# A change to a kernel

A Trainium2 kernel in Tile. Each change is traced through the code before it is run; then its result is given, and at the end why.

## The inputs

From the reference program:

~~~python
D_MODEL = 1024
BATCH = 1
SEQ = 256
DEPTH = 2
CTX_LEN = 256
GRID_W = 64
A_HEADS = 4
A_HEAD_DIM = 64
A_WIDTH = A_HEADS * 2 * A_HEAD_DIM
G_HEADS = 4
G_KEY_DIM = 128
G_VAL_DIM = 128
G_QK_WIDTH = G_HEADS * G_KEY_DIM
G_V_WIDTH = G_HEADS * G_VAL_DIM
CONV_K = 5
CHUNK = 64
N_EXPERTS = 16
N_GROUPS = 4
EXPERTS_PER_GROUP = N_EXPERTS // N_GROUPS
TOP_K = 2
GROUP_SCORE_TOPK = 2
D_EXPERT = 512
MOE_BLOCK = 256
Q_BLOCK = 128
ROPE_BASE = 10000.0
EPS = 1e-6
IN_SIZES = (A_WIDTH, A_WIDTH, A_WIDTH, 2 * G_QK_WIDTH + G_V_WIDTH, G_V_WIDTH, 2 * G_HEADS, 2 * G_HEADS, 2 * D_MODEL)
IN_OFFSETS = tuple(sum(IN_SIZES[:i + 1]) for i in range(len(IN_SIZES) - 1))
N_IN = sum(IN_SIZES)
kernel_name = 'hybrid_diffattn_gdn_moe_dit'
~~~

The reference program's inputs, by name, type and shape:

~~~text
x: float32 [1, 256, 1024]
c: float32 [1, 1024]
ctx: float32 [1, 256, 1024]
c_ctx: float32 [1024]
mod_w: float32 [2, 1024, 6144]
mod_b: float32 [2, 6144]
w_in: float32 [2, 1024, 5648]
conv_w: float32 [2, 5, 1536]
lam_q1: float32 [2, 64]
lam_k1: float32 [2, 64]
lam_q2: float32 [2, 64]
lam_k2: float32 [2, 64]
subln_g: float32 [2, 128]
a_log: float32 [2, 2, 4]
dt_bias: float32 [2, 2, 4]
onorm_g: float32 [2, 128]
w_pa: float32 [2, 512, 1024]
w_pb: float32 [2, 512, 1024]
w_o: float32 [2, 1024, 1024]
ln1_g: float32 [2, 1024]
ln1_b: float32 [2, 1024]
router_w: float32 [1024, 16]
router_b: float32 [16]
w_exp1: float32 [2, 16, 1024, 512]
w_exp3: float32 [2, 16, 1024, 512]
w_exp2: float32 [2, 16, 512, 1024]
ln2_g: float32 [2, 1024]
ln2_b: float32 [2, 1024]
~~~

## The kernel

This version passes the check below. Parts that the changes do not touch are left out, as marked.

~~~python
import math
from collections import deque
from contextlib import ExitStack
import numpy as np
import concourse.bass as bass
import concourse.tile as tile
from concourse import mybir
from concourse._compat import with_exitstack
F32 = mybir.dt.float32
F32R = mybir.dt.float32r
BF = mybir.dt.bfloat16
I32 = mybir.dt.int32
AF = mybir.ActivationFunctionType
OP = mybir.AluOpType
# ... lines 15 to 17 left out
D = 1024
NTOK = 512
SEQ_LAT = 256
EPS = 1e-6
ALPHA = 4.0 ** 0.25
NEXP = 16
CAP = 128
BIG = 1.0e30
# ... lines 26 to 31 stand in the diff
    blk = {}
    blk["ident"] = (r == c)
    blk["perm"] = (r == (c ^ 16))
# ... lines 35 to 38 left out
    a, half, fr = (p // 32) % 2, (p // 16) % 2, p % 16
# ... lines 40 to 48 left out
    blk["capP"] = np.concatenate([np.where(c >= r, 0, -BIG), np.where(c <= r, 0, -BIG)], 1)
    blk["lev"] = np.concatenate([(r // (2 * b) == c // (2 * b)) & ((r // b) % 2 == 0) & ((c // b) % 2 == 1)
                                 for b in (16, 32, 64)], 1)
    q = p % 32
    blk["sel2"] = (q[:, None] == np.arange(2)[None, :])
# ... lines 54 to 59 stand in the diff
        n += v.shape[1]
# ... lines 61 to 67 stand in the diff
    names = [chr(97 + i) for i in range(len(dims))]
    return ap.rearrange(f"p ({' '.join(names)}) -> p {' '.join(names)}",
                        **{k: d for k, d in zip(names[:-1], dims[:-1])})
def bc(ap, n):
    return ap[:, :, None].to_broadcast([128, ap.shape[1], n])
def width(ap):
    return math.prod(ap.shape[1:])
# ... lines 75 to 77 left out
    def v(self, *dims, o=0):
        return shaped(self.tile[:, o:o + math.prod(dims)], dims)
    def r(self, *dims, o=0):
        return self.v(*dims, o=o).bitcast(F32R)
class Event:
    def __init__(self, name=""):
        self.on, self.name = False, name
# ... lines 85 to 96 left out
class Scheduler:
# ... lines 98 to 100 left out
        self.slots = {}
        self.limit, self.count = {}, {}
# ... lines 103 to 110 left out
        self.slots[kind] = [list(range(n)), width_]
# ... lines 112 to 123 left out
    def give(self, b):
        self.slots[b.kind][0].append(b.k)
        self.count[b.cls] -= 1
    def spans(self, ap):
        name = ap.tensor.name
        key = self.phys.get(name, name)
        size = 2 if ap.dtype == BF else 4
        dims = ap.ap
# ... lines 132 to 156 left out
        key, a, b = self.spans(ap)
# ... lines 158 to 164 left out
    def rec(self, opts, outs, ins, nbytes=0):
        if self.cur is None:
            opts[0][2]()
            return
        self.cur.q.append(Op(opts, outs, ins, nbytes))
# ... lines 170 to 174 left out
    def free(self, *bufs):
        for b in bufs:
            self.then(lambda b=b: self.give(b))
    def set(self, ev):
        def f():
            ev.on = True
        self.then(f)
    def spawn(self, gen, prio, name=""):
        s = Strand(gen, prio, name)
        self.strands.append(s)
        return s
# ... lines 186 to 279 left out
def tile_kernel(ctx, tc, x_in, c_in, ctx_in, cctx_in, mod_w, mod_b, w_in, conv_w, lam_q1, lam_k1, lam_q2,
# ... lines 281 to 283 left out
    V, S, G, PE = nc.vector, nc.scalar, nc.gpsimd, nc.tensor
    ctx.enter_context(tc.manual_schedule())
    sb = ctx.enter_context(tc.tile_pool(name="sb", bufs=1))
    pp = ctx.enter_context(tc.tile_pool(name="pp", bufs=1, space=PSUM))
    dp = ctx.enter_context(tc.tile_pool(name="dp", bufs=1, space=DRAM))
    h_dram = dp.tile([NTOK, D], F32, name="h_dram")
    y_dram = dp.tile([2 * NTOK, D], F32, name="y_dram")
    x_dram = dp.tile([SEQ_LAT, D], F32, name="x_dram")
# ... lines 292 to 298 left out
        return sb.tile([128, sizes[kind]], F32, name=f"{kind}{k}", tag=f"{kind}{k}", bufs=1)
    SC = Scheduler(make)
# ... lines 301 to 305 left out
    def in_psum(ap):
        return SC.phys.get(ap.tensor.name, "")[:1] == ("bank",)
    def aps(*xs):
        return [x for x in xs if x is not None and not isinstance(x, (int, float))]
    def mm(o, a, b, start, stop):
        n = width(b)
        t = n / 2400 if b.dtype == BF or (b.dtype == F32R and n >= 256) else n / 600
        SC.rec([("PE", max(t, 0.03) + 0.003,
                 lambda: PE.matmul(o, a, b, start=start, stop=stop, skip_group_check=True))], [o], [a, b])
    def mm3(o, a, b, start, stop):
        mm(o, a[0], b[0], start, False)
        mm(o, a[0], b[1], False, False)
        mm(o, a[1], b[0], False, stop)
# ... lines 319 to 321 left out
    def dve(n, ps, r=1.0):
        return 0.065 + n * 0.00104 * (1.0 if ps else r) + (0.06 if ps else 0.0)
    def act(o, a, f=AF.Copy, bias=0.0, scale=1.0, accum_out=None):
        if f == AF.Copy and (not isinstance(bias, float) or not isinstance(scale, float)):
            f = AF.Identity
        k = {} if accum_out is None else {"accum_out": accum_out}
        SC.rec([("ACT", 0.19 + width(o) * 0.00084, lambda: S.activation(o, a, f, bias=bias, scale=scale, **k))],
               aps(o, accum_out), aps(a, bias, scale))
    def cpy(o, a):
        SC.rec([("ACT", 0.19 + width(o) * 0.00084, lambda: S.activation(o, a, AF.Copy, bias=0.0, scale=1.0)),
                ("DVE", dve(width(o), in_psum(a), 0.5), lambda: V.tensor_copy(o, a))], [o], [a])
    def tt(o, a, b, op, e="DVE"):
        opts = [("DVE", dve(width(o), in_psum(a) or in_psum(b)), lambda: V.tensor_tensor(out=o, in0=a, in1=b, op=op)),
                ("POOL", 0.1 + width(o) * 0.00218, lambda: G.tensor_tensor(out=o, in0=a, in1=b, op=op))]
        SC.rec({"DVE": opts[:1], "POOL": opts[1:], "ANY": opts}[e], [o], [a, b])
    def ts(o, a, s1, op0, s2=None, op1=None):
        if op1 is None:
            f = lambda: V.tensor_scalar(o, a, s1, None, op0=op0)
# ... lines 340 to 345 stand in the diff
                 lambda: V.scalar_tensor_tensor(o, a, s, b, op0=op0, op1=op1, **k))],
               aps(o, accum_out), aps(a, s, b))
    def vcopy(o, a):
        SC.rec([("DVE", dve(width(o), in_psum(a), 0.5), lambda: V.tensor_copy(o, a))], [o], [a])
    def vset(o, x, e="DVE"):
# ... lines 351 to 353 left out
        SC.rec([("DVE", dve(width(a), in_psum(a)), lambda: V.tensor_reduce(out=o, in_=a, axis=AX.X, op=op, **k))],
               [o], [a])
    def recip(o, a):
        SC.rec([("DVE", dve(width(o), False), lambda: V.reciprocal(o, a))], [o], [a])
    def dma(o, a, q="SP"):
        eng = {"SP": nc.sync, "POOL": G, "ACT": S}[q]
        SC.rec([(q, 1.0 if q == "POOL" else 0.1, lambda: eng.dma_start(o, a))], [o], [a],
               nbytes=4 * math.prod(o.shape))
    def dram(t, off, ap):
        return bass.AP(tensor=t.tensor, offset=t.offset + off, ap=ap)
    def split(h, lo, a):
        cpy(h, a)
        tt(lo, a, h.bitcast(F32), OP.subtract)
    def rsqrt(y, a, scale, z):
        ts(a, a, scale, OP.mult, EPS, OP.add)
        ts(y.bitcast(I32), a.bitcast(I32), 1, OP.arith_shift_right)
        ts(y.bitcast(I32), y.bitcast(I32), -1.0, OP.mult, float(0x5F3759DF), OP.add)
        for _ in range(3):
# ... lines 372 to 378 stand in the diff
            a = xs[:, i * 512:(i + 1) * 512]
            o = s6[:, i, :]
# ... lines 381 to 403 stand in the diff
    lev = shaped(K["lev"], (3, 128))
    capP = shaped(K["capP"], (2, 128))
    ones = sb.tile([128, 128], F32, name="ones")
    V.memset(ones, 1.0)
    ones_bf = sb.tile([128, 128], BF, name="ones_bf")
    V.memset(ones_bf, 1.0)
    modc = sb.tile([128, 2, 2, 8, 2], F32, name="modc")
    csil = sb.tile([128, 8, 32], F32, name="csil")
    rw = sb.tile([128, 8, 32], F32, name="rw")
    V.memset(rw, 0.0)
    rb = sb.tile([128, 16], F32, name="rb")
    lncols = sb.tile([128, 16], F32, name="lncols")
    stream = []
# ... lines 417 to 510 stand in the diff
    for key in mod_order:
        mod_ev[key] = Event(f"mod{key}")
    def start():
        cr = yield "t5"
# ... lines 515 to 521 left out
        act(th, b0, AF.Tanh, scale=0.5)
        ts(th, th, 0.5, OP.mult, 0.5, OP.add)
# ... lines 524 to 529 stand in the diff
        vset(zt.v(512), 0.0)
# ... lines 531 to 549 stand in the diff
            kind, half = i // 2, i % 2
            if kind < 2:
                bk = b.v(4, 2)
                for j in range(4):
                    mm(bk[:, j, :], part[:, j * 128:(j + 1) * 128], K["sel2"], True, False)
                    mm(bk[:, j, :], br[:, j * 128:(j + 1) * 128], ones[0:1, 0:2], False, True)
                ts(modc[:, l, kind, half * 4:half * 4 + 4, :], bk, float(kind), OP.add)
            else:
                bk = b.v(512)
# ... lines 559 to 572 left out
        Y = Layer()
        Y.l, Y.last = l, l == 1
        Y.n0 = 256 if l else 0
        Y.ntk = 512 - Y.n0
        Y.tiles = (2, 3) if l else (0, 1, 2, 3)
        Y.streams = (0,) if l else (0, 1)
        Y.x_ev = [Event(f"x{t}") for t in range(4)]
        Y.h_ev = [Event("h_ctx"), Event("h_lat")]
# ... lines 581 to 589 left out
        Y.x = yield ("page", "page")
# ... lines 591 to 593 left out
    def vectors(Y):
# ... lines 595 to 597 left out
        cb2 = yield "tiny"
        Y.vec, Y.cols = vb, (cb_, cb2)
# ... lines 600 to 603 left out
        for i, t in enumerate((lam_q1, lam_k1, lam_q2, lam_k2)):
            dma(vv[:, 128 + 64 * i:192 + 64 * i], dram(t, l * 64, [[0, 128], [1, 64]]), "POOL")
        dma(vv[:, 384:392], dram(a_log, l * 8, [[0, 128], [1, 8]]), "POOL")
        dma(vv[:, 392:400], dram(dt_bias, l * 8, [[0, 128], [1, 8]]), "POOL")
        tr(b.v(62), vv[:62, 0:128], ident[:62, :62])
# ... lines 609 to 615 stand in the diff
            return cb_.v(32)[:, i:i + 1] if i < 32 else cb2.v(32)[:, i - 32:i - 31]
        Y.cw = cw
        Y.sub_c, Y.on_c = cb2.v(32)[:, 28:29], cb2.v(32)[:, 29:30]
# ... lines 619 to 623 left out
        Y.nlam = vv[:, 402:403]
        tt(Y.nlam, lam[:, 1:2], lam[:, 0:1], OP.subtract)
        ts(Y.nlam, Y.nlam, -lam_init, OP.add)
        Y.nega = vv[:, 404:412]
        act(Y.nega, vv[:, 384:392], AF.Exp)
        ts(Y.nega, Y.nega, -1.0, OP.mult)
        Y.dtb = vv[:, 392:400]
        SC.set(Y.vec_ev)
# ... lines 632 to 640 stand in the diff
            for s in range(2):
                tt(sc[:, :, s], modc[:, 1, 1, :, s], lncols[:, 8:16], OP.mult)
                tt(modc[:, 1, 0, :, s], modc[:, 1, 0, :, s], sc[:, :, s], OP.add)
                tt(modc[:, 1, 1, :, s], modc[:, 1, 1, :, s], lncols[:, 0:8], OP.mult)
            SC.free(w)
        SC.set(Y.hpages_ev)
    def make_h(Y, seg):
        yield Y.hpages_ev
        l, s = Y.l, 1 - seg
# ... lines 650 to 664 stand in the diff
            SC.free(tmp)
        SC.set(Y.h_ev[seg])
        if l == 1:
            for i in (2 * seg, 2 * seg + 1):
                yield Y.prev.comb_ev[i]
# ... lines 670 to 684 stand in the diff
        Y.ktok, Y.vtok = Y.ktb.v(4, 4, 128), Y.vtb.v(4, 4, 128)
        Y.gv = Y.gb.v(16, 32)
        Y.rn = Y.gv[:, 12:14, 0:16].rearrange("p k (t h) -> p k t h", t=4)
        Y.sqb = yield "bank"
        Y.sqs = Y.sqb.v(2, 4, 4)
        SC.set(Y.gdn_ev)
    def conv_worker(Y, jobs):
        l = Y.l
        yield Y.gdn_ev
        yield Y.vec_ev
# ... lines 695 to 734 stand in the diff
        for hd in range(4):
            yield Y.conv_ev[part, hd]
        w, w2 = yield ("tiny", "tiny")
        o = 8 if Y.last and part == 0 else 0
        sq, z = w.v(16)[:, o:], w2.v(16)[:, o:]
        vcopy(sq, Y.sqs[:, 1 - part].rearrange("p a b -> p (a b)")[:, o:])
# ... lines 741 to 747 stand in the diff
        for hd in range(4):
            b = yield "bank"
# ... lines 750 to 755 left out
            for t in range(4):
                tr(b.v(4, 128)[:, t, :], kh[:, t, :])
# ... lines 758 to 763 stand in the diff
        yield Y.vec_ev
# ... lines 765 to 771 stand in the diff
        SC.free(b)
        b = yield "bank"
# ... lines 774 to 776 left out
        gv = Y.gv
        def g8(i):
            return shaped(gv[:, i, :], (4, 8))
        X, U, Z2, Z3, SP, BETA, GC, EGC, GT, EGL, KD_, NBE = (g8(i) for i in range(12))
        Y.KB, Y.BETA, Y.GC, Y.EGC, Y.EGL, Y.KD, Y.NBE = X, BETA, GC, EGC, EGL, KD_, NBE
# ... lines 782 to 788 left out
        act(U, U, AF.Exp, scale=-1.0)
# ... lines 790 to 803 left out
        bk = b.v(64)
# ... lines 805 to 826 left out
        for hd in range(4):
# ... lines 828 to 831 left out
        Y.pt = {}
# ... lines 833 to 836 left out
    def build(Y, t):
# ... lines 838 to 840 left out
        gk = yield "bank"
        for hd in range(4):
            kk = Y.kq(hd)[:, t, 0, :]
            mm(gk.v(4, 128)[:, hd], kk, kk, True, True)
        for d in range(2):
            A = Y.pt[t].v(4, 128, o=512 * d)
# ... lines 847 to 880 left out
    def double(Y, groups):
        for t, d in groups:
            si = t // 2
            yield Y.inv_ev[si]
            A, Um = Y.pt[t].v(4, 128, o=512 * d), Y.pt[t].v(4, 128, o=1024 + 512 * d)
# ... lines 886 to 936 left out
        for hd in range(4):
# ... lines 938 to 1025 left out
        Y.ybp = yield ("page", "page")
        SC.set(Y.yb_ev)
    def finish(Y, t):
# ... lines 1029 to 1034 left out
        sv, s2, rs, z = (w.v(32)[:, 4 * i:4 * i + 4] for i in range(4))
        for hd in range(4):
# ... lines 1037 to 1042 left out
        for hd in range(4):
# ... lines 1044 to 1049 left out
    def silu_z(Y):
        yield Y.h_ev[1]
        yield Y.room_ev
        Y.zb = yield "page"
        Y.zT = Y.zb.v(4, Y.ntk)
# ... lines 1055 to 1071 stand in the diff
        Y.qab, Y.kab, Y.vab = yield ("page", "page", "page")
        Y.qT, Y.kT, Y.va = Y.qab.v(4, Y.ntk), Y.kab.v(4, 512), Y.vab.v(4, 512)
        Y.att_n = 0
        SC.set(Y.att_ev)
    def att_worker(Y, jobs):
        yield Y.att_ev
        l = Y.l
        while jobs:
            key, i = jobs.pop(0)
            yield Y.h_ev[1]
# ... lines 1082 to 1104 stand in the diff
                b = yield "bank"
                mm(b.v(256), K["perm"], lat, True, True)
                tt(tmp.v(256), b.v(256), K["sin"], OP.mult)
# ... lines 1108 to 1112 left out
    def attend(Y, jobs):
        yield Y.att_ev
        for key in ("qa", "ka", "va"):
            for i in range(4):
                yield Y.att_j[key, i]
        n0 = Y.n0
        while jobs:
# ... lines 1120 to 1123 left out
            ss, rs, z = wa[:, 16:20], wa[:, 20:24], wa[:, 24:28]
# ... lines 1125 to 1168 left out
        Y.yap = yield ("page", "page")
# ... lines 1170 to 1175 left out
    def merge(Y):
        l, n0, ntk = Y.l, Y.n0, Y.ntk
# ... lines 1178 to 1180 left out
        for br in ("a", "b"):
            if br == "b":
# ... lines 1183 to 1185 left out
                SC.free(Y.zb, Y.ob, Y.gb)
                Y.mH = yield ("page", "page")
                Y.mL = yield ("page", "page")
# ... lines 1189 to 1204 stand in the diff
                if br == "a":
                    stt(mT(i), sg, 1.0, pb, OP.add, OP.mult)
                else:
                    stt(sg, sg, 1.0, pb, OP.add, OP.mult)
# ... lines 1209 to 1217 left out
        Y.xt = yield ("page", "page")
# ... lines 1219 to 1221 left out
        Y.gr = yield "page"
# ... lines 1223 to 1225 left out
    def out_proj(Y):
        l, n0 = Y.l, Y.n0
        yield Y.merged_ev
        yield Y.xin_ev
        limits(2, 8)
# ... lines 1231 to 1237 stand in the diff
            for i in range(4):
# ... lines 1239 to 1245 stand in the diff
                stt(xt[:, c], xt[:, c], ALPHA, tmp.v(256), OP.mult, OP.add)
                SC.free(tmp)
# ... lines 1248 to 1255 stand in the diff
        Y.lnb = yield "page"
        lg, lb = Y.lnb.v(2, D)[:, 0], Y.lnb.v(2, D)[:, 1]
        rows(lg, ln1_g, l)
        rows(lb, ln1_b, l)
        Y.mr = {}
        for s in Y.streams:
            Y.mr[s] = yield "page"
        for s in Y.streams:
# ... lines 1264 to 1266 left out
            tmp = yield "t5"
# ... lines 1268 to 1273 left out
        Y.sco = yield "bank"
        SC.set(Y.rows_ev)
    def moe_in(Y, i):
        t = Y.tiles[i]
        yield Y.wo_ev[t]
        xt = Y.xt[t // 2].v(2, D)[:, t % 2]
# ... lines 1280 to 1285 left out
        for hf in range(2):
            hb, hc, b = yield ("t5", "t5", "bank")
            perm = hb.v(4, 128).rearrange("p j q -> p q j")
            def half(v):
# ... lines 1290 to 1306 left out
        tt(xt, xt, Y.lnb.v(2, D)[:, 0], OP.mult, "POOL")
        tt(xt, xt, Y.lnb.v(2, D)[:, 1], OP.add, "POOL")
        SC.set(Y.res_ev[i])
    def moe_free(Y):
# ... lines 1311 to 1317 stand in the diff
        xs = yield ("page", "page")
        Y.xs = [xs[i // 2].v(1024, o=(i % 2) * 1024) for i in range(4)]
        Y.xsp = xs
        Y.ysp = yield "page"
# ... lines 1322 to 1325 left out
        Y.rt = yield "page"
# ... lines 1327 to 1379 left out
        Y.codes_i, Y.toks_i, Y.RK, Y.rh = codes_i, toks_i, RK, rh
        for e0 in range(0, NEXP, 4):
            b, ot, ot2 = yield ("bank", "t5", "t5")
            bk = b.v(16, 2)
# ... lines 1384 to 1397 left out
        Y.wts = wts
# ... lines 1399 to 1410 left out
        Y.more_i = more_i
# ... lines 1412 to 1428 left out
    def expert_in(Y):
        for e in range(NEXP):
            yield Y.xs_ev[e]
            xp = yield "xp"
            xh, xl = (xp.r(8, 128, o=o) for o in (0, 1024))
# ... lines 1434 to 1441 left out
    def expert_up(Y):
        l = Y.l
        for e in range(NEXP):
            yield Y.xT_ev[e]
            xp = Y.xp.pop(e)
            xh, xl = (xp.r(8, 128, o=o) for o in (0, 1024))
            bs = []
# ... lines 1449 to 1460 stand in the diff
    def expert_mid(Y):
        for e in range(NEXP):
            yield Y.up_ev[e]
            bs = Y.up.pop(e)
# ... lines 1465 to 1475 left out
    def expert_down(Y):
        l = Y.l
        for e in range(NEXP):
# ... lines 1479 to 1492 stand in the diff
    def expert_out(Y):
        nt = len(Y.tiles)
        for e in range(NEXP):
            yield Y.down_ev[e]
            ys = Y.ys.pop(e)
# ... lines 1498 to 1510 left out
    def overflow(Y):
        l, nt = Y.l, len(Y.tiles)
        wp = [SC.take("page") for _ in range(2)]
# ... lines 1514 to 1573 left out
    def ln_columns():
        cr, b = yield ("t5", "bank")
        dma(cr.v(512)[:8, :128], dram(ln2_g, 0, [[128, 8], [1, 128]]), "POOL")
        dma(cr.v(512)[8:16, :128], dram(ln2_b, 0, [[128, 8], [1, 128]]), "POOL")
        tr(b.v(16), cr.v(512)[:16, :128], ident[:16, :16])
        vcopy(lncols, b.v(16))
# ... lines 1580 to 1585 stand in the diff
        for s in Y.streams:
            yield from mod_rows(Y.gr2.v(2, D)[:, s], Y.l, 5, s)
        SC.set(Y.crows_ev)
    def combine(Y, Z, i):
        t = Y.tiles[i]
        yp = yield "page"
        y2 = yp.v(2, D)
        dma(yp.v(2048), y_dram[i * 256:(i + 1) * 256, :].rearrange("(p k) d -> p (k d)", k=2), ("SP", "ACT")[i % 2])
        yield Y.crows_ev
        xt = Y.xt[t // 2].v(2, D)[:, t % 2]
        act(y2[:, 0], y2[:, 0], AF.Identity, scale=Y.wts[:, i, 0:1])
        stt(y2[:, 0], y2[:, 1], Y.wts[:, i, 1:2], y2[:, 0], OP.mult, OP.add)
# ... lines 1598 to 1616 stand in the diff
        for i in range(len(Y.tiles)):
            yield Y.comb_ev[i]
        SC.free(Y.lnb2, Y.gr2)
    def open_layer(Y):
        R4, R2 = range(4), range(2)
        Y.q_ev = Event("q")
        Y.pt_ev = [Event(f"pt{i}") for i in R2]
        Y.blk_ev = [Event(f"blk{i}") for i in R4]
        Y.inv_ev = [Event(f"inv{i}") for i in R2]
# ... lines 1626 to 1629 left out
        Y.att_t = [Event(f"att{t}") for t in R4]
        Y.att_j = {(k, i): Event(f"{k}{i}") for k in ("qa", "ka", "va") for i in R4}
        Y.xp, Y.up, Y.mid, Y.ys = {}, {}, {}, {}
        for n in ("code", "xs", "xT", "up", "mid", "down"):
            setattr(Y, n + "_ev", [Event(f"{n}{e}") for e in range(NEXP)])
        Y.crows_ev = Event("crows")
        Y.conv_ev = {(p, h): Event(f"conv{p}{h}") for p in range(3) for h in range(4)}
        Y.scat = []
        sp = SC.spawn
# ... lines 1639 to 1642 left out
        sp(vectors(Y), 2, "vec")
        sp(h_pages(Y), 2, "hp")
        for seg in R2:
            sp(make_h(Y, seg), 2, f"h{seg}")
# ... lines 1647 to 1657 stand in the diff
        for si in R2:
            sp(invert(Y, si), 2.2 + .1 * si, f"inv{si}")
            a = 2 * si
            sp(double(Y, [(a, 0), (a + 1, 0)]), 2.75 + .02 * si, f"dbl{si}f")
# ... lines 1662 to 1679 left out
        sp(out_proj(Y), 6.9, "wo")
        sp(moe_rows(Y), 7, "rows")
        for i in range(len(Y.tiles)):
            sp(moe_in(Y, i), 6 + .01 * i, f"min{i}")
# ... lines 1684 to 1714 stand in the diff
        'router_b', 'w_exp1', 'w_exp3', 'w_exp2', 'ln2_g', 'ln2_b']
_OUTS = [((1, 256, 1024), 'float32')]
def kernel(**inputs):
# ... lines 1718 to 1722 left out
    for name in _INS + ['consts']:
        a = C_ARR if name == 'consts' else np.ascontiguousarray(inputs[name])
        arrays[f"in_{name}_dram"] = a
        args.append(nc.dram_tensor(f"in_{name}_dram", a.shape, mybir.dt.from_np(a.dtype), kind="ExternalInput").ap())
    for i, (shape, dtype) in enumerate(_OUTS):
        dt = mybir.dt.from_np(np.dtype(dtype))
        args.append(nc.dram_tensor(f"out_{i}_dram", shape, dt, kind="ExternalOutput").ap())
# ... lines 1730 to 1733 left out
~~~

## The check

Each version is built for the chip and then run in the instruction-level simulator with its race detector on. The run must end, and the outputs must be finite and agree with the reference within bounds. A version can fail by a data race, a semaphore race, a deadlock, NaN or inf, wrong values, a read of memory that it has not written, or a refusal by the build. The simulator fills memory that was never written with NaN and refuses most reads of bytes that still belong to an earlier tile. Tile gives a tile its slot at its first write; tiles of one tag take their slots in the order in which the code first writes them, while other ready work may be reordered; a deadlock over slots is found when the kernel is built. The race detector takes semaphore waits and drains, with what follows from them, as order. Queue order serves between TensorE's matmuls and transposes, except in the row-tile case below; on another engine it does not order a compute instruction's write after an earlier compute instruction's read, whatever the distance. It also counts as data races, when nothing orders them, two engines on one PSUM bank and 32-partition quadrant, reads included; two matmuls from different row tiles of one tiling mode into one bank and quadrant; and two Pool instructions in which different Q7 cores both read or both write the same 16 partitions, the cores being counted from each operand's start partition. A wait on an engine's compute instruction covers its earlier compute instructions. Most reads of SBUF or PSUM bytes last written under another tensor's name are refused, padding included.

## Change 1, to the kernel above

~~~diff
--- before.py
+++ after.py
@@ -26,6 +26,7 @@
 G_MIN = -120.0
 N_PAGE, N_T5, N_TINY, N_BANK = 20, 16, 14, 8
 SHARED = {"raw": "page", "hl": "page", "xp": "page"}
+C_BF = ("lev", "triS", "iota1", "capA", "capP")
 def const_layout():
     p = np.arange(128)
     r, c = p[:, None], p[None, :]
@@ -54,6 +55,7 @@
     blk["selR"] = (q[:, None] == np.arange(16)[None, :])
     blk["p2"] = (2 * p)[:, None]
     blk["pref"] = np.broadcast_to(16 - np.arange(16)[None, :], (128, 16))
+    blk = dict(sorted(blk.items(), key=lambda kv: kv[0] not in C_BF))
     off, n = {}, 0
     for k, v in blk.items():
         off[k] = (n, v.shape[1])
@@ -61,7 +63,6 @@
     arr = np.concatenate([np.asarray(v, np.float32) for v in blk.values()], 1)
     return off, np.ascontiguousarray(arr)
 C_OFF, C_ARR = const_layout()
-C_BF = ("lev", "triS", "iota1", "capA", "capP")
 def shaped(ap, dims):
     if len(dims) == 1:
         return ap
@@ -340,6 +341,10 @@
         else:
             f = lambda: V.tensor_scalar(o, a, s1, s2, op0=op0, op1=op1)
         SC.rec([("DVE", dve(width(o), in_psum(a), 0.5), f)], [o], aps(a, s1, s2))
+    def affine(o, a, s, b):
+        SC.rec([("ACT", 0.19 + width(o) * 0.00084, lambda: S.activation(o, a, AF.Identity, bias=b, scale=s)),
+                ("DVE", dve(width(o), in_psum(a), 0.5),
+                 lambda: V.tensor_scalar(o, a, s, b, op0=OP.mult, op1=OP.add))], [o], [a, s, b])
     def stt(o, a, s, b, op0, op1, accum_out=None):
         k = {} if accum_out is None else {"accum_out": accum_out}
         SC.rec([("DVE", dve(width(o), in_psum(a) or in_psum(b)),
@@ -372,7 +377,7 @@
             tt(z, a, y, OP.mult)
             stt(z, z, -0.5, y, OP.mult, OP.mult)
             stt(y, z, 1.5, y, OP.add, OP.mult)
-    def normalize(xs, w):
+    def moments(xs, w):
         s6 = shaped(w[:, 0:12], (2, 6))
         mv, rs, z = w[:, 12:14], w[:, 14:15], w[:, 15:16]
         for i in range(2):
@@ -381,23 +386,20 @@
             SC.rec([("DVE", dve(512, False), lambda o=o, a=a: V.bn_stats(o, a))], [o], [a])
         SC.rec([("DVE", 0.08, lambda: V.bn_aggr(mv, s6))], [mv], [s6])
         rsqrt(rs, mv[:, 1:2], 1.0, z)
-        ts(xs, xs, mv[:, 0:1], OP.subtract, rs, OP.mult)
+        return mv[:, 0:1], rs
+    def normalize(xs, w):
+        mu, rs = moments(xs, w)
+        ts(xs, xs, mu, OP.subtract, rs, OP.mult)
     K = {}
     nfl = sum(n for k, (o, n) in C_OFF.items() if k not in C_BF)
     nbf = sum(n for k, (o, n) in C_OFF.items() if k in C_BF)
     cf = sb.tile([128, nfl], F32, name="cf")
     cb = sb.tile([128, nbf], BF, name="cb")
-    fo = bo = 0
     stage = SC.take("page")
+    S.dma_start(stage.v(nbf), consts_in[:, :nbf])
+    S.dma_start(cf, consts_in[:, nbf:])
     for k, (o, n) in C_OFF.items():
-        if k in C_BF:
-            S.dma_start(stage.v(nbf)[:, bo:bo + n], consts_in[:, o:o + n])
-            K[k] = cb[:, bo:bo + n]
-            bo += n
-        else:
-            S.dma_start(cf[:, fo:fo + n], consts_in[:, o:o + n])
-            K[k] = cf[:, fo:fo + n]
-            fo += n
+        K[k] = cb[:, o:o + n] if k in C_BF else cf[:, o - nbf:o - nbf + n]
     V.tensor_copy(cb, stage.v(nbf))
     SC.give(stage)
     ident = K["ident"]
@@ -417,94 +419,119 @@
     shapes, uses = {}, {}
     raw_p, raw_ev, parts, parts_ev = {}, {}, {}, {}
     def add(key, k, n, sp, t, off, rs, ks, n_uses=1):
-        shapes[key], uses[key] = (k, n), n_uses
-        raw_ev[key], parts_ev[key] = Event(f"raw{key}"), Event(f"parts{key}")
+        raw_ev[key] = Event(f"raw{key}")
+        halves = [] if sp is None else [0] if sp == "" else [0, 1]
+        dims = (k, n // 2) if sp == "n" else (k // 2, n) if sp == "k" else (k, n)
+        for p in halves:
+            shapes[key, p], uses[key, p], parts_ev[key, p] = dims, n_uses, Event(f"parts{key}{p}")
         if ks == n:
             src = dram(t, off, [[rs, 128], [1, k * n]])
         else:
             src = dram(t, off, [[rs, 128], [ks, k], [1, n]])
-        stream.append((key, src, sp, (k * n,) if ks == n else (k, n)))
+        stream.append((key, src, sp, (k, n), ks == n, halves))
     def loader():
-        for key, src, _, dims in stream:
+        for key, src, _, dims, flat, _ in stream:
             b = yield "raw"
-            dma(b.v(*dims), src)
+            dma(b.v(math.prod(dims)) if flat else b.v(*dims), src)
             raw_p[key] = b
             SC.set(raw_ev[key])
     def splitter():
-        for key, _, sp, _ in stream:
-            if not sp:
+        for key, _, sp, (k, n), _, halves in stream:
+            if sp is None:
                 continue
             yield raw_ev[key]
-            H, L = yield ("hl", "hl")
-            n = math.prod(shapes[key])
             b = raw_p.pop(key)
-            for o in range(0, n, 1024):
-                m = min(1024, n - o)
-                split(H.r(m, o=o), L.r(m, o=o), b.v(m, o=o))
-            SC.free(b)
-            parts[key] = (H, L)
-            SC.set(parts_ev[key])
-    def wget(key):
-        yield parts_ev[key]
-        return [x.r(*shapes[key]) for x in parts[key]]
-    def wdone(key):
+            for p in halves:
+                w = yield "hl"
+                src = b.v(k, n)
+                if sp == "n":
+                    src = src[:, :, p * (n // 2):(p + 1) * (n // 2)]
+                elif sp == "k":
+                    src = src[:, p * (k // 2):(p + 1) * (k // 2), :]
+                split(w.r(*shapes[key, p]), w.r(*shapes[key, p], o=1024), src)
+                if p == halves[-1]:
+                    SC.free(b)
+                parts[key, p] = w
+                SC.set(parts_ev[key, p])
+    def wget(key, p=0):
+        yield parts_ev[key, p]
+        return [parts[key, p].r(*shapes[key, p], o=o) for o in (0, 1024)]
+    def wdone(key, p=0):
         def f():
-            uses[key] -= 1
-            if not uses[key]:
-                for b in parts.pop(key):
-                    SC.give(b)
+            uses[key, p] -= 1
+            if not uses[key, p]:
+                SC.give(parts.pop((key, p)))
         SC.then(f)
     NI = w_in.shape[2]
-    def add_win(l, key, c0, n=256, n_uses=1):
-        add((l,) + key, 8, n, True, w_in, l * D * NI + c0, NI, 128 * NI, n_uses)
+    def add_win(l, key, c0, n=256, sp="n", n_uses=1):
+        add((l,) + key, 8, n, sp, w_in, l * D * NI + c0, NI, 128 * NI, n_uses)
     mod_order = []
-    def mods(l, a, b):
-        for i in range(a, b):
+    def mods(l, *which):
+        for i in which:
             mod_order.append((l, i))
             for r in range(2):
-                add((l, "mod", i, r), 4, 512, False, mod_w, l * D * 6144 + r * 512 * 6144 + i * 512, 6144,
+                add((l, "mod", i, r), 4, 512, None, mod_w, l * D * 6144 + r * 512 * 6144 + i * 512, 6144,
                     128 * 6144)
-    def add_w4(l, key, t, half):
-        add((l, key, half), 4, 512, True, t, l * 512 * D + half * 512, D, 128 * D)
-    mods(0, 0, 4)
-    for l in range(2):
-        later = [(0, i) for i in range(4, 12)] + [(1, i) for i in range(4)] if l == 0 else \
-            [(1, i) for i in range(4, 12)]
-        def some(n):
-            for _ in range(n):
-                if later:
-                    a, b = later.pop(0)
-                    mods(a, b, b + 1)
-        add_win(l, ("ab",), 3584, 16)
-        for key, c0 in (("gk", 2048), ("gv", 2560), ("gq", 1536)):
-            for i in range(2):
-                add_win(l, (key, i), c0 + 256 * i, n_uses=2)
-        for key, c0 in (("qa", 0), ("ka", 512), ("va", 1024), ("z", 3072)):
-            for i in range(2):
-                add_win(l, (key, i), c0 + 256 * i, n_uses=4 if key == "va" else 2)
-                some(1)
-        for br, gate0, wp in (("a", 3600, w_pa), ("b", 4624, w_pb)):
-            for i in range(4):
-                add_win(l, ("g" + br, i), gate0 + 256 * i, n_uses=2)
-                if i % 2 == 0:
-                    add_w4(l, "p" + br, wp, i // 2)
-                    some(1)
-                    uses[(l, "p" + br, i // 2)] = 4
-        some(12)
-        for i in range(4):
-            add((l, "wo", i), 8, 256, True, w_o, l * D * D + 256 * i, D, 128 * D)
+    COLS = {"gk": 2048, "gv": 2560, "gq": 1536, "qa": 0, "ka": 512, "va": 1024, "z": 3072, "ga": 3600, "gb": 4624}
+    def win(l, *keys):
+        for key in keys:
+            if key == "ab":
+                add_win(l, ("ab",), 3584, 16, "")
+            elif key[0] == "p":
+                half = int(key[-1])
+                add((l, key[:2], half), 4, 512, "n", w_pa if key[1] == "a" else w_pb, l * 512 * D + half * 512, D,
+                    128 * D, 2)
+            else:
+                i, key = int(key[-1]), key[:-1]
+                add_win(l, (key, i), COLS[key] + 256 * i, sp="k" if key == "va" else "n", n_uses=4 if key == "va" else 1)
+    def moe_units(l):
         for e in range(NEXP + 1):
             if e < NEXP:
                 for nm, t in (("w1", w_exp1), ("w3", w_exp3)):
                     for i in range(2):
-                        add((l, nm, e, i), 4, 512, True, t, (l * NEXP + e) * 1024 * 512 + i * 2048, 4096, 512)
+                        add((l, nm, e, i), 4, 512, "k", t, (l * NEXP + e) * 1024 * 512 + i * 2048, 4096, 512)
             if e:
                 for i in range(2):
-                    add((l, "w2", e - 1, i), 2, 1024, True, w_exp2, (l * NEXP + e - 1) * 512 * 1024 + i * 2048, 4096,
+                    add((l, "w2", e - 1, i), 2, 1024, "k", w_exp2, (l * NEXP + e - 1) * 512 * 1024 + i * 2048, 4096,
                         1024)
-    def limits(raw, hl):
+    def wo_units(l):
+        for i in range(4):
+            add((l, "wo", i), 8, 256, "k", w_o, l * D * D + 256 * i, D, 128 * D)
+    mods(0, 0, 2, 1, 3)
+    win(0, "ab", "gk0", "gk1", "gv0", "gv1", "gq0", "gq1", "qa0", "qa1")
+    mods(0, 4)
+    win(0, "ka0", "ka1")
+    mods(0, 5)
+    win(0, "va0", "va1")
+    mods(0, 6)
+    win(0, "z0", "z1")
+    mods(0, 7)
+    for br in "ab":
+        win(0, f"p{br}0", f"g{br}0")
+        mods(0, 8 if br == "a" else 10)
+        win(0, f"g{br}1", f"p{br}1", f"g{br}2")
+        mods(0, 9 if br == "a" else 11)
+        win(0, f"g{br}3")
+    wo_units(0)
+    moe_units(0)
+    mods(1, 0, 2, 1, 3)
+    win(1, "gq0", "gq1", "ab", "gk0")
+    mods(1, 4, 5, 6, 7)
+    win(1, "gk1", "gv0", "gv1", "qa0", "qa1")
+    mods(1, 8)
+    win(1, "ka0", "ka1")
+    mods(1, 9)
+    win(1, "va0", "va1")
+    mods(1, 10)
+    win(1, "z0", "z1")
+    mods(1, 11)
+    for br in "ab":
+        win(1, f"p{br}0", f"g{br}0", f"g{br}1", f"p{br}1", f"g{br}2", f"g{br}3")
+    wo_units(1)
+    moe_units(1)
+    def limits(raw, hl, xp=0):
         def f():
-            SC.limit["raw"], SC.limit["hl"] = raw, hl
+            SC.limit.update(raw=raw, hl=hl, xp=xp, page=N_PAGE - raw - hl - xp)
         SC.then(f)
     csil_ev = Event("csil")
     mod_ev = {}
@@ -524,6 +551,8 @@
         tt(csil[:, :, :2].rearrange("p k s -> p s k"), shaped(b0, (2, 8)), shaped(th, (2, 8)), OP.mult)
         SC.free(cr, b, w)
         SC.set(csil_ev)
+    def later():
+        yield A.h_ev[0]
         dma(rw[:, :, :16], dram(router_w, 0, [[128, 128], [16, 8], [1, 16]]), "POOL")
         dma(rb, dram(router_b, 0, [[0, 128], [1, 16]]), "POOL")
         zt = yield "t5"
@@ -531,19 +560,23 @@
         for i in range(8):
             dma(inv_dram[i // 4][:, (i % 4) * 512:(i % 4) * 512 + 512], zt.v(512), "POOL")
         SC.free(zt)
+        yield A.vec_ev
+        yield from ln_columns()
     def modulation():
         yield csil_ev
         for l, i in mod_order:
+            yield raw_ev[(l, "mod", i, 0)]
+            b = yield "bank"
+            bk = b.v(512)
             for r in range(2):
                 yield raw_ev[(l, "mod", i, r)]
-            br_, pt_, b = yield ("t5", "t5", "bank")
-            br, part, bk = br_.v(512)[0:1, :], pt_.v(512), b.v(512)
-            dma(br_.v(512)[0:2, :], dram(mod_b, l * 6144 + i * 512, [[0, 2], [1, 512]]))
-            for r in range(2):
                 W = raw_p.pop((l, "mod", i, r))
                 for j in range(4):
                     mm(bk[32 * j:32 * j + 32, :], csil[:, 4 * r + j, :], W.v(4, 512)[:, j, :], r == 0, r == 1)
                 SC.free(W)
+            br_, pt_ = yield ("t5", "t5")
+            br, part = br_.v(512)[0:1, :], pt_.v(512)
+            dma(br_.v(512)[0:2, :], dram(mod_b, l * 6144 + i * 512, [[0, 2], [1, 512]]))
             cpy(part, bk)
             SC.free(b)
             b = yield "bank"
@@ -609,7 +642,7 @@
         ts(cb_.v(32), b.v(62)[:, :32], 0.5, OP.mult)
         ts(cb2.v(28), b.v(62)[:, 32:60], 0.5, OP.mult)
         ts(cb2.v(32)[:, 28:29], b.v(62)[:, 60:61], 1.0 - lam_init, OP.mult)
-        vcopy(cb2.v(32)[:, 29:30], b.v(62)[:, 61:62])
+        ts(cb2.v(32)[:, 29:30], b.v(62)[:, 61:62], 0.5, OP.mult)
         SC.free(b)
         def cw(tap, ch):
             i = tap * 12 + ch
@@ -632,9 +665,9 @@
     def h_pages(Y):
         Y.hH = yield ("page", "page")
         Y.hL = yield ("page", "page")
-        for i in range(4):
-            yield mod_ev[(Y.l, i)]
         if Y.l == 1:
+            for i in range(4):
+                yield mod_ev[(1, i)]
             yield ln_ev
             w = yield "tiny"
             sc = w.v(8, 2)
@@ -650,15 +683,16 @@
         for t in (2 * seg, 2 * seg + 1):
             yield Y.x_ev[t]
         for k in range(0, 8, 2):
-            b = yield "bank"
-            tmp = yield "t5"
+            yield mod_ev[l, k // 4]
+            yield mod_ev[l, 2 + k // 4]
+            tmp, b = yield ("t5", "bank")
             p, h = b.v(2, 256), tmp.v(2, 256)
             for kk in range(2):
                 for i in range(2):
                     tr(p[:, kk, i * 128:(i + 1) * 128],
                        Y.x[seg].v(2, D)[:, i, (k + kk) * 128:(k + kk + 1) * 128])
             for kk in range(2):
-                ts(h[:, kk], p[:, kk], modc[:, l, 1, k + kk, s:s + 1], OP.mult, modc[:, l, 0, k + kk, s:s + 1], OP.add)
+                affine(h[:, kk], p[:, kk], modc[:, l, 1, k + kk, s:s + 1], modc[:, l, 0, k + kk, s:s + 1])
             SC.free(b)
             hh, hl = (pg[k // 4].r(4, 512)[:, k % 4:k % 4 + 2, seg * 256:seg * 256 + 256] for pg in (Y.hH, Y.hL))
             split(hh, hl, h)
@@ -670,15 +704,15 @@
         SC.free(Y.x[seg])
     def hpart(Y, k):
         return [pg[k // 4].r(4, 512)[:, k % 4] for pg in (Y.hH, Y.hL)]
-    def proj_T(Y, b, W, c0, n0, m=128):
+    def proj_T(Y, b, W, n0, m=128):
         for k in range(8):
-            mm3(b[:m, n0:512], [w[:, k, c0:c0 + m] for w in W], [x[:, n0:512] for x in hpart(Y, k)], k == 0, k == 7)
+            mm3(b[:m, n0:512], [w[:, k, :] for w in W], [x[:, n0:512] for x in hpart(Y, k)], k == 0, k == 7)
     def gdn_begin(Y):
         yield Y.h_ev[1]
+        limits(2, 4)
         kq = yield ("page", "page")
         Y.kqp = kq
         Y.ktb, Y.vtb = yield ("page", "page")
-        limits(2, 4)
         Y.gb, s0, s1 = yield ("t5", "t5", "t5")
         Y.Sb = (s0, s1)
         Y.kq = lambda hd: kq[hd // 2].v(2, 4, 2, 128)[:, hd % 2]
@@ -695,40 +729,41 @@
         while jobs:
             part, hd = jobs.pop(0)
             key = (l, ("gq", "gk", "gv")[part], hd // 2)
-            W = yield from wget(key)
+            W = yield from wget(key, hd % 2)
             s0 = 1 if Y.last and part == 0 else 0
             if s0 == 0:
                 yield Y.h_ev[0]
             ns = 2 - s0
-            a_, t_, b = yield ("t5", "t5", "bank")
-            proj_T(Y, b.v(512), W, (hd % 2) * 128, s0 * 256)
-            wdone(key)
+            a_, b = yield ("t5", "bank")
+            proj_T(Y, b.v(512), W, s0 * 256)
+            wdone(key, hd % 2)
             ch = part * 4 + hd
-            src = b.v(2, 256)[:, s0:]
-            acc_, th_ = a_.v(512)[:, s0 * 256:], t_.v(512)[:, s0 * 256:]
+            src, th_ = b.v(2, 256)[:, s0:], b.v(512)[:, s0 * 256:]
+            acc_ = a_.v(512)[:, s0 * 256:]
             acc = shaped(acc_, (ns, 256))
             act(acc, src, AF.Identity, scale=Y.cw(2, ch))
             for tap in (0, 1, 3, 4):
                 d = tap - 2
                 lo, hi = max(0, -d), 256 - max(0, d)
                 stt(acc[:, :, lo:hi], src[:, :, lo + d:hi + d], Y.cw(tap, ch), acc[:, :, lo:hi], OP.mult, OP.add)
-            SC.free(b)
             act(th_, acc_, AF.Tanh)
             a4, th4 = shaped(acc_, (2 * ns, 128)), shaped(th_, (2 * ns, 128))
             if part < 2:
                 dst = Y.kq(hd)[:, 2 * s0:, 1 - part, :]
                 stt(dst, th4, 1.0, a4, OP.add, OP.mult)
-                act(th4, dst, AF.Square)
+                SC.free(b)
+                act(a4, dst, AF.Square)
                 for t in range(2 * ns):
-                    mm(Y.sqs[:, 1 - part, 2 * s0 + t, hd:hd + 1], th4[:, t, :], ones[:, 0:1], True, True)
+                    mm(Y.sqs[:, 1 - part, 2 * s0 + t, hd:hd + 1], a4[:, t, :], ones[:, 0:1], True, True)
             else:
                 stt(acc_, th_, 1.0, acc_, OP.add, OP.mult)
+                SC.free(b)
                 tb = yield "bank"
                 for t in range(4):
                     tr(tb.v(4, 128)[:, t, :], a4[:, t, :])
                 cpy(Y.vtok[:, :, hd, :], tb.v(4, 128))
                 SC.free(tb)
-            SC.free(a_, t_)
+            SC.free(a_)
             SC.set(Y.conv_ev[part, hd])
     def norms(Y, part):
         yield Y.gdn_ev
@@ -741,7 +776,6 @@
         rsqrt(Y.gv[:, 13 - part, o:16], sq, 1.0, z)
         SC.free(w, w2)
         if part == 0:
-            SC.free(Y.sqb)
             ts(Y.gv[:, 13, o:16], Y.gv[:, 13, o:16], 128.0 ** -0.5, OP.mult)
             SC.set(Y.q_ev)
             return
@@ -758,6 +792,10 @@
             cpy(Y.ktok[:, :, hd, :], b.v(4, 128))
             SC.free(b)
         SC.set(Y.k_norm_ev)
+    def sq_end(Y):
+        yield Y.q_ev
+        yield Y.k_norm_ev
+        SC.free(Y.sqb)
     def decay_gates(Y):
         l = Y.l
         yield Y.gdn_ev
@@ -765,7 +803,7 @@
         yield Y.h_ev[0]
         W = yield from wget((l, "ab"))
         ab_, b = yield ("t5", "bank")
-        proj_T(Y, b.v(512), W, 0, 0, 16)
+        proj_T(Y, b.v(512), W, 0, 16)
         wdone((l, "ab"))
         ab = ab_.v(512)
         cpy(ab[:16, :], b.v(512)[:16, :])
@@ -1055,17 +1093,15 @@
         n0, ntk = Y.n0, Y.ntk
         for hd in range(4):
             key = (Y.l, "z", hd // 2)
-            W = yield from wget(key)
+            W = yield from wget(key, hd % 2)
             if n0 == 0:
                 yield Y.h_ev[0]
-            ta, tb, b = yield ("t5", "t5", "bank")
-            proj_T(Y, b.v(512), W, (hd % 2) * 128, n0)
-            wdone(key)
-            act(ta.v(ntk), b.v(512)[:, n0:], AF.Tanh, scale=0.5)
-            act(tb.v(ntk), b.v(512)[:, n0:], scale=0.5)
+            b = yield "bank"
+            proj_T(Y, b.v(512), W, n0)
+            wdone(key, hd % 2)
+            act(Y.zT[:, hd, :], b.v(512)[:, n0:], AF.Tanh, scale=0.5)
+            stt(Y.zT[:, hd, :], Y.zT[:, hd, :], 1.0, b.v(512)[:, n0:], OP.add, OP.mult)
             SC.free(b)
-            stt(Y.zT[:, hd, :], ta.v(ntk), 1.0, tb.v(ntk), OP.add, OP.mult)
-            SC.free(ta, tb)
         SC.set(Y.z_ev)
     def att_begin(Y):
         yield Y.gdn_ev
@@ -1082,23 +1118,25 @@
             if key == "va":
                 for c in range(2):
                     W = yield from wget((l, key, c))
+                    W2 = yield from wget((l, key, c), 1)
                     if i < 2:
                         yield Y.h_ev[0]
                     b = yield "bank"
                     for k in range(8):
-                        mm3(b.v(256), [x[:, i * 128:(i + 1) * 128] for x in hpart(Y, k)], [w[:, k, :] for w in W],
-                            k == 0, k == 7)
+                        mm3(b.v(256), [x[:, i * 128:(i + 1) * 128] for x in hpart(Y, k)],
+                            [w[:, k % 4, :] for w in (W, W2)[k // 4]], k == 0, k == 7)
                     wdone((l, key, c))
+                    wdone((l, key, c), 1)
                     cpy(Y.va[:, i, c * 256:(c + 1) * 256], b.v(256))
                     SC.free(b)
             else:
                 dst, m0 = (Y.qT, Y.n0) if key == "qa" else (Y.kT, 0)
-                W = yield from wget((l, key, i // 2))
+                W = yield from wget((l, key, i // 2), i % 2)
                 if m0 == 0:
                     yield Y.h_ev[0]
                 tmp, b = yield ("t5", "bank")
-                proj_T(Y, b.v(512), W, (i % 2) * 128, m0)
-                wdone((l, key, i // 2))
+                proj_T(Y, b.v(512), W, m0)
+                wdone((l, key, i // 2), i % 2)
                 cpy(dst[:, i, :], b.v(512)[:, m0:])
                 SC.free(b)
                 lat = dst[:, i, 256 - m0:]
@@ -1189,16 +1227,16 @@
             yp = Y.yap if br == "a" else Y.ybp
             y = [p.r(4, ntk) for p in yp]
             for i in range(8):
-                Wg = yield from wget((l, "g" + br, i // 2))
-                Wp = yield from wget((l, "p" + br, i // 4))
+                Wg = yield from wget((l, "g" + br, i // 2), i % 2)
+                Wp = yield from wget((l, "p" + br, i // 4), (i % 4) // 2)
                 sg_, bg, bp = yield ("t5", "bank", "bank")
-                proj_T(Y, bg.v(512), Wg, (i % 2) * 128, n0)
-                wdone((l, "g" + br, i // 2))
+                proj_T(Y, bg.v(512), Wg, n0)
+                wdone((l, "g" + br, i // 2), i % 2)
                 pb = bp.v(512)[:, :ntk]
                 for k in range(4):
-                    mm3(pb, [w[:, k, (i % 4) * 128:(i % 4 + 1) * 128] for w in Wp], [x[:, k, :] for x in y],
+                    mm3(pb, [w[:, k, (i % 2) * 128:(i % 2 + 1) * 128] for w in Wp], [x[:, k, :] for x in y],
                         k == 0, k == 3)
-                wdone((l, "p" + br, i // 4))
+                wdone((l, "p" + br, i // 4), (i % 4) // 2)
                 sg = sg_.v(ntk)
                 act(sg, bg.v(512)[:, n0:], AF.Tanh, scale=0.5)
                 SC.free(bg)
@@ -1231,7 +1269,8 @@
         Wo = []
         for i in range(4):
             W = yield from wget((l, "wo", i))
-            Wo.append(W)
+            W2 = yield from wget((l, "wo", i), 1)
+            Wo.append((W, W2))
         for t in Y.tiles:
             tk = slice(t * 128 - n0, (t + 1) * 128 - n0)
             xt = Y.xt[t // 2].v(2, D)[:, t % 2]
@@ -1239,7 +1278,7 @@
                 tmp, b = yield ("t5", "bank")
                 for k in range(8):
                     mm3(b.v(256), [p[k // 4].r(4, Y.ntk)[:, k % 4, tk] for p in (Y.mH, Y.mL)],
-                        [w[:, k, :] for w in Wo[i]], k == 0, k == 7)
+                        [w[:, k % 4, :] for w in Wo[i][k // 4]], k == 0, k == 7)
                 c = slice(i * 256, (i + 1) * 256)
                 tt(tmp.v(256), b.v(256), Y.gr.v(2, D)[:, 1 if t < 2 else 0, c], OP.mult)
                 SC.free(b)
@@ -1248,8 +1287,9 @@
             SC.set(Y.wo_ev[t])
         for i in range(4):
             wdone((l, "wo", i))
+            wdone((l, "wo", i), 1)
         SC.free(*Y.mH, *Y.mL, Y.gr)
-        limits(3, 6)
+        limits(3, 6, 2)
     def moe_rows(Y):
         l = Y.l
         yield Y.merged_ev
@@ -1311,7 +1351,7 @@
         for i in range(len(Y.tiles)):
             yield Y.res_ev[i]
         SC.free(Y.lnb, *Y.mr.values())
-        limits(6, 6)
+        limits(6, 6, 2)
     def route(Y):
         l, nt = Y.l, len(Y.tiles)
         yield Y.wo_ev[3]
@@ -1449,12 +1489,12 @@
             for nm in ("w1", "w3"):
                 b = yield "bank"
                 bs.append(b)
-                for i in range(2):
-                    W = yield from wget((l, nm, e, i))
-                    for j in range(4):
-                        mm3(b.v(512), [x[:, 4 * i + j, :] for x in (xh, xl)], [w[:, j, :] for w in W],
-                            i == 0 and j == 0, i == 1 and j == 3)
-                    wdone((l, nm, e, i))
+                for i in range(4):
+                    W = yield from wget((l, nm, e, i // 2), i % 2)
+                    for j in range(2):
+                        k = 2 * i + j
+                        mm3(b.v(512), [x[:, k, :] for x in (xh, xl)], [w[:, j, :] for w in W], k == 0, k == 7)
+                    wdone((l, nm, e, i // 2), i % 2)
             SC.free(xp)
             Y.up[e] = bs
             SC.set(Y.up_ev[e])
@@ -1479,14 +1519,12 @@
             yield Y.mid_ev[e]
             g = Y.mid.pop(e)
             ys = yield ("bank", "bank")
-            for i in range(2):
-                W = yield from wget((l, "w2", e, i))
-                for j in range(2):
-                    k = 2 * i + j
-                    for n in range(2):
-                        mm3(ys[n].v(512), [x.r(4, 128)[:, k] for x in g],
-                            [w[:, j, n * 512:(n + 1) * 512] for w in W], k == 0, k == 3)
-                wdone((l, "w2", e, i))
+            for k in range(4):
+                W = yield from wget((l, "w2", e, k // 2), k % 2)
+                for n in range(2):
+                    mm3(ys[n].v(512), [x.r(4, 128)[:, k] for x in g], [w[:, 0, n * 512:(n + 1) * 512] for w in W],
+                        k == 0, k == 3)
+                wdone((l, "w2", e, k // 2), k % 2)
             SC.free(*g)
             Y.ys[e] = ys
             SC.set(Y.down_ev[e])
@@ -1580,6 +1618,8 @@
         SC.free(cr, b)
         SC.set(ln_ev)
     def combine_rows(Y):
+        yield Y.down_ev[NEXP - 4]
+        limits(4, 6, 2)
         Y.lnb2, Y.gr2 = yield ("page", "page")
         rows(Y.lnb2.v(2, D)[:, 0], ln2_g, Y.l)
         rows(Y.lnb2.v(2, D)[:, 1], ln2_b, Y.l)
@@ -1598,19 +1638,23 @@
         tt(y2[:, 0], y2[:, 0], Y.gr2.v(2, D)[:, 1 if t < 2 else 0], OP.mult)
         stt(xt, xt, ALPHA, y2[:, 0], OP.mult, OP.add)
         w = yield "tiny"
-        normalize(xt, w.v(32))
+        lg, lb = Y.lnb2.v(2, D)[:, 0], Y.lnb2.v(2, D)[:, 1]
+        if Y.last:
+            mu, rs = moments(xt, w.v(32))
+            for o in range(0, D, 512):
+                c = slice(o, o + 512)
+                stt(xt[:, c], xt[:, c], mu, lg[:, c], OP.subtract, OP.mult)
+                stt(xt[:, c], xt[:, c], rs, lb[:, c], OP.mult, OP.add)
+                dma(dram(out, (t - 2) * 128 * D + o, [[D, 128], [1, 512]]), xt[:, c], ("SP", "ACT")[o // 512])
+        else:
+            normalize(xt, w.v(32))
+            SC.set(Z.x_ev[t])
+            if t >= 2:
+                xo = y2[:, 1]
+                tt(xo, xt, lg, OP.mult, "POOL")
+                tt(xo, xo, lb, OP.add, "POOL")
+                dma(x_dram[(t - 2) * 128:(t - 1) * 128, :], xo, "POOL")
         SC.free(w)
-        if Z is not None:
-            SC.set(Z.x_ev[t])
-        if t >= 2:
-            e = "DVE" if Y.last else "POOL"
-            xo = y2[:, 1]
-            tt(xo, xt, Y.lnb2.v(2, D)[:, 0], OP.mult, e)
-            tt(xo, xo, Y.lnb2.v(2, D)[:, 1], OP.add, e)
-            if Y.last:
-                dma(dram(out, (t - 2) * 128 * D, [[D, 128], [1, D]]), xo)
-            else:
-                dma(x_dram[(t - 2) * 128:(t - 1) * 128, :], xo, "POOL")
         SC.free(yp)
         SC.set(Y.comb_ev[i])
     def combine_end(Y):
@@ -1647,11 +1691,12 @@
         sp(gdn_begin(Y), 2, "gdn")
         sp(o_page(), 2, "o")
         sp(decay_gates(Y), 2.5, "ab")
-        jobs = [(1, h) for h in R4] + [(2, h) for h in R4] + [(0, h) for h in R4]
+        jobs = [(p, h) for p in ((0, 1, 2) if Y.last else (1, 2, 0)) for h in R4]
         for i in range(3):
             sp(conv_worker(Y, jobs), 3 + i * .01, f"conv{i}")
         sp(norms(Y, 1), 2.6, "normk")
         sp(norms(Y, 0), 4, "normq")
+        sp(sq_end(Y), 2, "sqe")
         sp(chunk_pages(Y), 2.7, "pt")
         for t in R4:
             sp(build(Y, t), 2.7 + .01 * t, f"build{t}")
@@ -1684,31 +1729,31 @@
         sp(moe_free(Y), 6, "mfree")
         sp(route(Y), -1, "route")
         sp(gathers(Y), 4, "gather")
+        sp(combine_rows(Y), 5, "crows")
         return [sp(expert_in(Y), 6.8, "expX"), sp(expert_up(Y), 7, "expU"), sp(expert_mid(Y), 6.5, "expM"),
                 sp(expert_down(Y), 6.9, "expD"), sp(expert_out(Y), 6.5, "expY")]
     A, B = new_layer(0), new_layer(1)
-    SC.limit["raw"], SC.limit["hl"], SC.limit["xp"] = 4, 4, 2
+    limits(6, 4)
     SC.spawn(start(), 0, "start")
     SC.spawn(loader(), 0, "loader")
     SC.spawn(splitter(), 1, "splitter")
     SC.spawn(modulation(), 1.5, "mods")
     SC.spawn(load_x(A), 0, "x")
+    SC.spawn(later(), 2, "later")
     ex = open_layer(A)
     SC.run(ex)
     overflow(A)
-    SC.limit["raw"], SC.limit["hl"] = 2, 4
-    SC.spawn(ln_columns(), 1, "ln")
     B.prev = A
-    SC.spawn(combine_rows(A), 1, "crows")
+    limits(4, 4)
     B.x = A.xt
-    for i in range(4):
-        SC.spawn(combine(A, B, i), 2, f"comb{i}")
+    for n, i in enumerate((2, 3, 0, 1)):
+        SC.spawn(combine(A, B, i), 1.5 + .01 * n, f"comb{i}")
     SC.spawn(combine_end(A), 2, "cend")
     ex = open_layer(B)
     SC.run(ex)
     overflow(B)
-    fin = [SC.spawn(combine_rows(B), 1, "crows")]
-    fin += [SC.spawn(combine(B, None, i), 2, f"comb{i}") for i in range(2)]
+    limits(2, 2)
+    fin = [SC.spawn(combine(B, None, i), 2, f"comb{i}") for i in range(2)]
     SC.run(fin)
 _INS = ['x', 'c', 'ctx', 'c_ctx', 'mod_w', 'mod_b', 'w_in', 'conv_w', 'lam_q1', 'lam_k1', 'lam_q2', 'lam_k2',
         'subln_g', 'a_log', 'dt_bias', 'onorm_g', 'w_pa', 'w_pb', 'w_o', 'ln1_g', 'ln1_b', 'router_w',
~~~

### Trace

1. The hunks in order.
- `C_BF` moves up, and `blk` is sorted with those keys first.
- `affine` gives ACT or DVE a PSUM read with two [128,1] scalars.
- `normalize` is split into `moments` plus a subtract/multiply.
- The constants load with two DMAs.
- Weights are split into halves, each one "hl" page with high at 0 and low at 1024.
- The stream is reordered, and `limits` also sets `xp` and `page`.
- Router loads, zeroing and `ln_columns` move to `later`.
- `modulation` takes its bank earlier.
- `make_h` waits for modulation per half.
- `conv_worker` puts tanh into its PSUM bank, and `sq_end` frees `sqb`.
- `silu_z` drops a factor 0.5, which column 29 takes up.
- `va`, merge, `wo` and the experts index halves.
- `combine_rows` starts inside the layer, and the last combine stores two column halves.

2. Constants. The sort is stable with False first, so the five `C_BF` keys occupy columns 0 to nbf-1. `K[k] = cb[:, o:o + n]` is then a direct index, and `cf[:, o - nbf:o - nbf + n]` starts at 0 for the first fp32 block. Both DMAs cover exactly the two ranges. `C_BF` is defined before `const_layout()` runs.

3. Half sizes. For "n", (8,256) gives (8,128) and (4,512) gives (4,256). For "k", (8,256) gives (4,256), (4,512) gives (2,512), and (2,1024) gives (1,1024). Each is 1024 elements, so `o=1024` never overlaps the high part, and 2048 floats fill the page. "ab" has 128 elements. Mod units have `halves` empty and are skipped by `if sp is None`.

4. Half indices.
- `expert_up`, i=0, 1, 3: unit 0 half 0 gives k=0,1; unit 0 half 1 gives k=2,3; unit 1 half 1 gives k=6,7. The unit holds four k rows and the half two, which agrees.
- `expert_down`, k=0, 2, 3: units 0, 1, 1 and halves 0, 0, 1, with `w[:, 0, ...]` the only row.
- Merge, i=5: gate unit 2 half 1, projection unit 1 half 0, columns 128 to 255 of 256. That is column 640 of the output, as i=5 requires.
- `va`: k=0..3 read W and 4..7 read W2, each four rows.

5. Use counts. A conv, q, k or z half is used once and declared 1. Each projection half serves two values of i and is declared 2. Each `va` half serves four tiles and is declared 4. `wo` halves are released once, with `wdone(..., 1)` for the second. No half is given back early or kept.

6. Could hl run dry in a cycle? `va` needs four halves together, and the limit there is 4. `out_proj` needs eight after `limits(2, 8)`. Merge starts with p0h0, p0h1, g0h0, g0h1; i=1 releases p0h0 and g0h0 is already gone, so the stream moves on. Layer 1 consumes gq first and its jobs run parts 0, 1, 2, matching `win(1, "gq0", "gq1", "ab", "gk0")`.

7. Modulation holds a bank while awaiting the second raw page. Each raw page is released after its four matmuls, so one page at a time suffices where two were needed before. Earlier stream entries need consumers with banks; seven remain besides this one. Start is r==0 and stop r==1 in each quadrant, so accumulation is intact.

8. Page limits. `N_PAGE - raw - hl - xp` gives 10 at (6,4), 14 at (2,4), 10 at (2,8), 9 at (3,6,2), 6 at (6,6,2), 8 at (4,6,2), 12 at (4,4).
- Start of layer 0: x 2 and h 4 make 6. `limits(2, 4)` now precedes the kq request.
- Output projection: mH and mL 4, xt 2, gr 1, lnb 1, mr 2 make 10.
- MoE: xt 2, lnb 1, mr 2, xs 2, ysp 1, rt 1 make 9; then lnb and mr go, leaving 6. `combine_rows` raises to 8 for its two.
The printed totals fit with no slack. Further page requests in the left-out route, chunk and overflow lines cannot be counted, nor can how `take` treats the limit.

9. Layer 1 opening, limit 12: x 2, lnb2 and gr2, up to four yp, h 4 make 12. Combines have priority 1.5 and request yp at once, so they finish and release; `o_page` merely waits.

10. `limits` is now also called outside a strand, through `SC.then`, whose body is not printed. Whether it acts at once with `cur` None, as `rec` does, is not shown; nothing printed contradicts it.

11. Conv in PSUM. `act(th_, acc_, AF.Tanh)` overwrites the bank after the four tap reads; reads and write are declared through `SC.rec`. ACT may write fp32 to PSUM, and the next `stt` has one PSUM tensor input, which the Trainium skill's PSUM page permits. The bank is freed after that `stt`; Square then reuses `a4`, whose last reader was the same `stt`, again declared. With `s0 = 1`, `src` and `th_` both cover columns 256 to 511.

12. `sqb`: in layer 1 norm q finishes first, so a free there would lose k sums. `sq_end` waits for `q_ev` and `k_norm_ev`, both set after the copies out of the bank. That closes it.

13. Gate scale: zT is now z(1+tanh(z/2)), twice the former value. `ts(cb2.v(32)[:, 29:30], ..., 0.5, OP.mult)` halves `on_c`. The use in `finish` is left out, but a per-column gain multiplied by z cancels exactly.

14. `make_h`: for k=0,2 it waits for mods 0 and 2, for k=4,6 for 1 and 3, matching `kind, half = i // 2, i % 2`. In layer 1 `h_pages` still waits for all four and `ln_ev` before folding. `later` sets `ln_ev` during layer 0. `rw` and the zeroed inverse table are issued after the first h half, `rw` far ahead of `moe_in` and routing, though by no printed event; the earlier code had none printed either, and for `rw` the chain from h through merge and `out_proj` separates them.

15. Last combine: (x-mu)·g then ·rs+b equals the normalised form. `rs` is produced in `moments` before either `stt`, and `w` is freed after them. Tiles 2 and 3 with o = 0 and 512 cover the whole output, each DMA reading the columns just written.

16. Weighing: no index, scale or lifetime error was found. The riskiest new access is the tanh write into the conv bank, closed by `SC.free(b)` standing after the `stt` that reads it. The remaining doubt is a slot deadlock or failed `take` under the exact page limits. The forecast is a pass.

Verdict before the run: it passes the check (chance of passing: 80 in 100).

### Result

The version passed the check.

## Why change 1 passed

A near version deadlocked:

~~~text
DeadlockException: Deadlock detected!
Tile page1_8990 (needed by I-8991, InstDMACopy from kernel.py::365) is waiting for a slot of tag 'page1' (without tag= or offset=, a tile's tag is its name) of pool 'sb' (bufs=1); all of that tag's slots are held by page1_8921.
Tile bank7_8963 (needed by I-8975, InstMatmult from kernel.py::315) is waiting for a slot of tag 'bank7' (without tag= or offset=, a tile's tag is its name) of pool 'pp' (bufs=1); all of that tag's slots are held by bank7_8396.
If the tiles on a line above must be live at the same time, raise bufs= for their tag or give some of them another tag.
  line 1771, in kernel: with _tile.TileContext(nc) as tc:
~~~

From that version to this one:

~~~diff
--- before.py
+++ after.py
@@ -777,5 +777,4 @@
         SC.free(w, w2)
         if part == 0:
-            SC.free(Y.sqb)
             ts(Y.gv[:, 13, o:16], Y.gv[:, 13, o:16], 128.0 ** -0.5, OP.mult)
             SC.set(Y.q_ev)
@@ -794,4 +793,8 @@
             SC.free(b)
         SC.set(Y.k_norm_ev)
+    def sq_end(Y):
+        yield Y.q_ev
+        yield Y.k_norm_ev
+        SC.free(Y.sqb)
     def decay_gates(Y):
         l = Y.l
@@ -1694,4 +1697,5 @@
         sp(norms(Y, 1), 2.6, "normk")
         sp(norms(Y, 0), 4, "normq")
+        sp(sq_end(Y), 2, "sqe")
         sp(chunk_pages(Y), 2.7, "pt")
         for t in R4:
~~~

The easiest place to break was the lifetime of the bank `Y.sqb`. Both q and k convolutions write square sums there, through `mm(Y.sqs[:, 1 - part, ...])`, and `norms` reads them out for each part.

Layer 1 now takes `jobs` as parts 0, 1, 2, so `norms(Y, 0)` can finish while the k convolutions have still to write the bank. Freed there, the bank goes to another strand while matmuls traced later still name the old tile. The old tile cannot release until they run, the new tile needs its slot, and `tc.manual_schedule()` holds each engine to the written order: a cycle.

The near version kept `SC.free(Y.sqb)` in the `part == 0` branch. Its message says `bank7_8963`, needed by matmul I-8975, waits for `bank7_8396`. The older tile is likely `Y.sqb`; the message does not name the buffer. The only differing lines move that free. The `page1` line may be part of the same cycle or only a stall behind it; the message does not say.

Here `sq_end` waits for `q_ev` and `k_norm_ev`, both set after the `vcopy` from `Y.sqs`, whatever the part order. In the kernel before the change both layers ran parts 1, 2, 0, so the k sums were issued ahead of q. The one-slot tags and the two waits come from the message; the cycle is read from the moved free.

On a chip. No chip run of this version is shown, and a pass in the simulator leaves that open.

The trace in hindsight. Step 12 decided it: the free waits on both events.

False steps:
- Step 12, "would lose k sums": the near version's build ended in a slot deadlock, so no values existed to lose.
- Step 7, "seven remain besides this one": while `Y.sqb` is held, 8 - 1 - 1 = 6.
- Step 8, "fit with no slack": its own first total is 6 of 10, leaving four; its later totals, 10 of 10, 9 of 9, 6 of 6 and 8 of 8, are the tight ones.

Steps 8, 9 and 10 rested on left-out page requests and on the unprinted `take` and `then`. The pass settles for this build that the page limits and the `limits` calls outside strands do not deadlock. Step 14 left the router loads and the zeroing without a printed event; the simulator's pass covers that order there.

To carry over. When a change reorders the producers that share one PSUM bank, check that the bank's free waits for every producer's and reader's completion event, not for the group that used to come last.
